# A change to a kernel

A Trainium2 kernel in Tile for eight cores. Each change is traced through the code before it is run; then its result is given, and at the end why.

## The inputs

From the reference program:

~~~python
D_MODEL = 1024
BATCH = 1
SEQ = 2048
DEPTH = 2
DEC_BATCH = 1
DEC_SEQ = 512
PAST_LEN = 128
MIX_WIDTH = D_MODEL
POOL_WIDTH = MIX_WIDTH // 2
ATTN_WIDTH = MIX_WIDTH - POOL_WIDTH
POOL_WINDOWS = (2, 4, 8, 16)
N_POOL_GROUPS = len(POOL_WINDOWS)
POOL_GROUP_DIM = POOL_WIDTH // N_POOL_GROUPS
DIFF_HEAD_DIM = 64
N_HEADS = ATTN_WIDTH // (2 * DIFF_HEAD_DIM)
V_HEAD_DIM = 2 * DIFF_HEAD_DIM
ROPE_THETA = 10000.0
Q_BLOCK = 128
NORM_EPS = 1e-6
SUBLN_EPS = 1e-5
IN_WIDTH = 2 * POOL_WIDTH + 4 * ATTN_WIDTH
SPLIT_POINTS = (POOL_WIDTH, 2 * POOL_WIDTH, 2 * POOL_WIDTH + ATTN_WIDTH,
                2 * POOL_WIDTH + 2 * ATTN_WIDTH, 2 * POOL_WIDTH + 3 * ATTN_WIDTH)
kernel_name = "hybrid_pool_diffattn_encoder"
_drawn_inputs = setup_float32
def setup_float32(seed: int = 0) -> dict:
    key = jax.random.key(0)
    ks = jax.random.split(key, 14)
    f32 = jnp.float32
    return {
        "x_prompt": jax.random.normal(ks[0], (BATCH, SEQ, D_MODEL), f32),
        "x_sample": jax.random.normal(ks[1], (DEC_BATCH, DEC_SEQ, D_MODEL), f32),
        "pre_norm_g": 1.0 + 0.02 * jax.random.normal(ks[2], (DEPTH, D_MODEL), f32),
        "w_in": jax.random.normal(ks[3], (DEPTH, D_MODEL, IN_WIDTH), f32) * D_MODEL ** -0.5,
        "pool_w": jax.random.normal(ks[4], (DEPTH, N_POOL_GROUPS, POOL_GROUP_DIM, POOL_GROUP_DIM), f32) * POOL_GROUP_DIM ** -0.5,
        "pool_scale": 1.0 + 0.02 * jax.random.normal(ks[5], (DEPTH, POOL_WIDTH), f32),
        "lambda_q1": 0.1 * jax.random.normal(ks[6], (DEPTH, DIFF_HEAD_DIM), f32),
        "lambda_k1": 0.1 * jax.random.normal(ks[7], (DEPTH, DIFF_HEAD_DIM), f32),
        "lambda_q2": 0.1 * jax.random.normal(ks[8], (DEPTH, DIFF_HEAD_DIM), f32),
        "lambda_k2": 0.1 * jax.random.normal(ks[9], (DEPTH, DIFF_HEAD_DIM), f32),
        "subln_g": 1.0 + 0.02 * jax.random.normal(ks[10], (DEPTH, V_HEAD_DIM), f32),
        "w_out": jax.random.normal(ks[11], (DEPTH, MIX_WIDTH, D_MODEL), f32) * MIX_WIDTH ** -0.5,
        "post_norm_g": 1.0 + 0.02 * jax.random.normal(ks[12], (DEPTH, D_MODEL), f32),
    }
def setup_float32(seed=0):
    import zlib
    import numpy as np
    out = dict(_drawn_inputs(seed))
    spreads = {}
    factors = {'pool_scale': 3.444, 'lambda_q2': 2.851, 'subln_g': 3.72, 'post_norm_g': 2.752}
    for name, (base, spread) in spreads.items():
        noise = np.random.default_rng([zlib.crc32(name.encode()), seed]).standard_normal(out[name].shape)
        drawn = base * np.exp(spread * noise) if base else spread * noise
        out[name] = __import__('jax').numpy.asarray(drawn.astype(out[name].dtype))
    for name, factor in factors.items():
        out[name] = (out[name] * factor).astype(out[name].dtype)
    return out
def setup_inputs():
    return {k: jnp.asarray(v).astype(jnp.bfloat16) for k, v in setup_float32(0).items()}
~~~

## The kernel

This version passes the check below.

~~~python
import math
from collections import deque
import ml_dtypes
import numpy as np
import concourse.bass as bass
from concourse import mybir
F32 = mybir.dt.float32
BF16 = mybir.dt.bfloat16
I32 = mybir.dt.int32
ACT = mybir.ActivationFunctionType
ALU = mybir.AluOpType
AX = mybir.AxisListType
D = 1024
DEPTH = 2
H = 4
TP = 256
TS = 64
TOK = TP + TS
VW = 516
GROUPS = [list(range(8))]
ROWS = {0: 128, 1: 128, 2: 64}
ZLO, ZHI = 1e-26, 1e26
LN_EPS, SUB_EPS = 1e-6, 1e-5
def input_shard_spec():
    ranks = ("core_a", "core_b", "hbm")
    return {"x_prompt": (None, ranks, None), "x_sample": (None, ranks, None)}
def _tables():
    inv = (10000.0 ** (-np.arange(0, 64, 2, dtype=np.float32) / np.float32(64))).astype(np.float32)
    dims = np.arange(128) % 32
    cs = np.zeros((8, 128, 2, TOK), np.float32)
    cnt = np.zeros((8, 4, TOK), np.float32)
    for r in range(8):
        pos = np.concatenate([r * TP + np.arange(TP), r * TS + np.arange(TS)]).astype(np.float32)
        ang = inv[dims][:, None] * pos[None, :]
        cs[r, :, 0] = np.cos(ang)
        cs[r, :, 1] = np.sin(ang)
        for g in range(4):
            w = 2 << g
            for lo_, n, s, t0 in ((0, TP, 2048, r * TP), (TP, TS, 512, r * TS)):
                t = t0 + np.arange(n)
                lo = np.clip(t - w // 2, 0, s)
                hi = np.clip(t - w // 2 + w, 0, s)
                cnt[r, g, lo_:lo_ + n] = 1.0 / (hi - lo)
    rot = np.zeros((128, 128), np.float32)
    for m in range(128):
        if m % 64 < 32:
            rot[m + 32, m] = -1.0
        else:
            rot[m - 32, m] = 1.0
    blk = np.zeros((128, 2), np.float32)
    blk[:64, 0] = 1.0
    blk[64:, 1] = 1.0
    consts = np.concatenate([rot, np.eye(128, dtype=np.float32), blk], axis=1)
    return cs, cnt, consts
class _Kernel:
    CH = {"A": (128, 320), "B": (0, 128)}
    def __init__(self, tc, ins, outs):
        self.tc, self.nc, self.ins, self.outs = tc, tc.nc, ins, outs
        cs, cnt, cm = _tables()
        self.cs_d = self.nc.inline_tensor(cs)
        self.cnt_d = self.nc.inline_tensor(cnt.astype(ml_dtypes.bfloat16))
        self.cm_d = self.nc.inline_tensor(cm.astype(ml_dtypes.bfloat16))
    def load_consts(self):
        nc, ins, pool = self.nc, self.ins, self.const
        self.x = pool.tile([128, 3, D], BF16, name="x")
        nc.sync.dma_start(out=self.x[:, 1, :], in_=ins["x_prompt"][0, 128:256, :])
        nc.sync.dma_start(out=self.x[0:64, 2, :], in_=ins["x_sample"][0, :, :])
        nc.sync.dma_start(out=self.x[:, 0, :], in_=ins["x_prompt"][0, 0:128, :])
        rows = pool.tile([32, 128], BF16, name="rows")
        cb = pool.tile([128, 258], BF16, name="cb")
        nc.scalar.dma_start(out=cb[:], in_=self.cm_d[:, :])
        self.rot, self.ident = cb[:, 0:128], cb[:, 128:256]
        nc.scalar.dma_start(out=rows[0:16, :], in_=ins["pre_norm_g"].rearrange("l (a b) -> (l a) b", b=128))
        nc.scalar.dma_start(out=rows[16:24, :], in_=ins["pool_scale"].rearrange("l (a b) -> (l a) b", b=128))
        nc.scalar.dma_start(out=rows[24:26, :], in_=ins["subln_g"][:, :])
        self.w = {}
        self.load_w(0, ("k",))
        self.gpid = nc.gpsimd.partition_id()
        self.cs = pool.tile([128, 2, TOK], F32, name="cs")
        nc.gpsimd.dma_start(out=self.cs[:], in_=self.cs_d[bass.ds(self.gpid, 1), :, :, :].rearrange("o p a t -> p (o a) t"))
        self.load_w(0, ("v", "q", "u"))
        pg = self.ps_pj.tile([128, 32], BF16, name="pg", tag="pj")
        self.nhalf = pool.tile([128, 1], F32, name="nhalf")
        nc.vector.memset(self.nhalf[:], -0.5)
        self.qz = pool.tile([128, H, 2, TOK], BF16, name="qz")
        nc.vector.memset(self.qz[:], 0.0)
        self.vl = pool.tile([128, 3, VW], BF16, name="vl")
        nc.vector.memset(self.vl[:], 1.0)
        self.ea = pool.tile([128, 10, 128], BF16, name="ea")
        nc.vector.memset(self.ea[:], 0.0)
        self.rz = pool.tile([128, DEPTH, 3, H, 2], F32, name="rz")
        nc.vector.memset(self.rz[:], 1.0)
        warm = self.ps_av.tile([128, 512], F32, name="warm", tag="av")
        for i in range(10):
            nc.tensor.matmul(warm[:], self.qz[:, 0, 0, 0:128], self.qz[:, 0:4, 0, 0:128], start=True, stop=True)
        nc.tensor.transpose(pg[:, 0:26], rows[0:26, :], self.ident[0:26, 0:26])
        self.gv = pool.tile([128, 32], F32, name="gv")
        nc.vector.tensor_copy(self.gv[:, 0:26], pg[:, 0:26])
    def late_consts(self):
        nc, ins, pool = self.nc, self.ins, self.const
        lam4 = self.work.tile([128, 4, DEPTH * 64], BF16, name="lam4", tag="tt")
        for i, n in enumerate(("lambda_q1", "lambda_k1", "lambda_q2", "lambda_k2")):
            nc.sync.dma_start(out=lam4[:, i, :], in_=ins[n][:, :].rearrange("l d -> (l d)").partition_broadcast(128))
        self.cnt = pool.tile([128, 4, TOK], BF16, name="cnt")
        nc.gpsimd.dma_start(out=self.cnt[:], in_=self.cnt_d[bass.ds(self.gpid, 1), :, :].rearrange("o g t -> (o g t)").partition_broadcast(128))
        self.pw = pool.tile([128, DEPTH, 4, 128], BF16, name="pw")
        nc.sync.dma_start(out=self.pw[:], in_=ins["pool_w"].rearrange("l g c d -> c l g d"))
        self.load_postg(0)
        self.subg = pool.tile([128, DEPTH], F32, name="subg")
        prod = self.work.tile([128, 2, DEPTH, 64], F32, name="lprod", tag="tt")
        nc.vector.tensor_tensor(prod[:, 0], lam4[:, 0, :].rearrange("p (l d) -> p l d", l=DEPTH), lam4[:, 1, :].rearrange("p (l d) -> p l d", l=DEPTH), op=ALU.mult)
        nc.vector.tensor_tensor(prod[:, 1], lam4[:, 2, :].rearrange("p (l d) -> p l d", l=DEPTH), lam4[:, 3, :].rearrange("p (l d) -> p l d", l=DEPTH), op=ALU.mult)
        ls = pool.tile([128, 2, DEPTH], F32, name="ls")
        nc.vector.reduce_sum(ls[:], prod[:], axis=AX.X)
        le = pool.tile([128, 2, DEPTH], F32, name="le")
        nc.scalar.activation(le[:], ls[:], ACT.Exp)
        self.nlam = pool.tile([128, DEPTH], F32, name="nlam")
        nc.vector.tensor_tensor(self.nlam[:], le[:, 1], le[:, 0], op=ALU.subtract)
        for l in range(DEPTH):
            li = 0.8 - 0.6 * math.exp(-0.3 * l)
            nc.vector.tensor_scalar(self.nlam[:, l:l + 1], self.nlam[:, l:l + 1], -li, None, op0=ALU.add)
            nc.vector.tensor_scalar(self.subg[:, l:l + 1], self.gv[:, 24 + l:25 + l], 0.5 * (1.0 - li), None, op0=ALU.mult)
        self.pscale = pool.tile([128, DEPTH * 4], F32, name="pscale")
        nc.vector.tensor_scalar(self.pscale[:], self.gv[:, 16:24], 0.5, None, op0=ALU.mult)
    def load_postg(self, l):
        self.postg = self.const.tile([128, D], BF16, name="postg", tag="postg")
        self.nc.sync.dma_start(out=self.postg[:], in_=self.ins["post_norm_g"][l, :].partition_broadcast(128))
    def load_w(self, l, names, after=None):
        nc, ins = self.nc, self.ins
        cols = {"u": 0, "zp": 512, "q": 1024, "k": 1536, "v": 2048, "za": 2560}
        for n in names:
            t = self.wpool.tile([128, 8, 512], BF16, name="w_" + n, tag="w", bufs=6)
            if n in ("o0", "o1"):
                c = 512 * int(n[1])
                src = ins["w_out"][l, :, c:c + 512]
            else:
                src = ins["w_in"][l, :, cols[n]:cols[n] + 512]
            d = nc.sync.dma_start(out=t[:], in_=src.rearrange("(k p) n -> p k n", p=128))
            if after is not None:
                self.tc.add_manual_dep(d.ins, after.ins.name, mybir.DependencyInfo(mybir.DependencyClass.Sync, mybir.DependencyReason.DATA), reason="exchange first")
            self.w[n] = t
    def fill(self, us):
        if self.hold > 0:
            self.hold -= us + 0.55
            return
        self.debt += us
        while self.debt > 0 and self.fq:
            c = self.step(self.fq, True)
            self.debt = self.debt - c if c >= 0 else 0
    def step(self, q, stream=False):
        try:
            c = next(q[0])
        except StopIteration:
            q.popleft()
            return 0.0
        if c >= 0:
            return c
        if stream:
            self.hold = -c
            return -1.0
        w = -c
        while w > 0 and self.fq2:
            w -= max(0.0, self.step(self.fq2))
        return 0.0
    def drain(self):
        self.hold = self.debt = 0
        while self.fq:
            self.step(self.fq)
    def drain2(self):
        while self.fq2:
            self.step(self.fq2)
        self.flush_pend()
    def run(self, *gens):
        for g in gens:
            self.fq.append(g)
        self.drain()
    def rstd(self, out, mean, eps, part=None):
        eng = self.nc.gpsimd
        if part is None:
            eng.tensor_scalar(out, mean, eps, None, op0=ALU.add)
        else:
            eng.tensor_scalar(out, mean, eps, part, op0=ALU.add, op1=ALU.add)
        eng.tensor_tensor(out, out, self.nhalf[0:out.shape[0], :], op=ALU.pow)
    def square(self, src, m, acc):
        junk = self.work.tile([128, 512], BF16, name="junk", tag="junk")
        self.nc.scalar.activation(junk[0:m], src, ACT.Square, scale=1.0 / 32.0, accum_out=acc)
    def start_norms(self):
        nc, x = self.nc, self.x
        for t in (1, 2, 0):
            m = ROWS[t]
            rs = self.small.tile([128, 1], F32, name="prs", bufs=6)
            ms = self.small.tile([128, 2], F32, name="ms")
            junk = self.work.tile([128, D], BF16, name="junk0", tag="h")
            if t == 2:
                nc.vector.tensor_tensor_reduce(junk[0:m], x[0:m, t, :], x[0:m, t, :], 1.0 / D, 0.0, op0=ALU.mult, op1=ALU.add, accum_out=ms[0:m, 0:1])
            else:
                nc.scalar.activation(junk[0:m], x[0:m, t, :], ACT.Square, scale=1.0 / 32.0, accum_out=ms[0:m, 0:1])
            self.rstd(rs[0:m], ms[0:m, 0:1], LN_EPS)
            self.prs[t] = rs
    def prenorm(self, l, t):
        nc = self.nc
        m = ROWS[t]
        h = self.work.tile([128, D], BF16, name="h", tag="h")
        nc.vector.tensor_scalar(h[0:m], self.x[0:m, t, :], self.prs[t][0:m], None, op0=ALU.mult)
        yield -0.4
        pt = self.ps_pj.tile([128, 8, 128], BF16, name="pt", tag="pj")
        for k in range(8):
            nc.tensor.transpose(pt[:, k, 0:m], h[0:m, k * 128:(k + 1) * 128], self.ident[0:m, 0:m])
        a, b = t * 128, t * 128 + m
        g = self.gv[:, 8 * l:8 * l + 8]
        for k in range(5, 8):
            nc.scalar.mul(self.hT[:, k, a:b], pt[:, k, 0:m], g[:, k:k + 1])
        nc.vector.tensor_tensor(self.hT[:, 0:5, a:b], pt[:, 0:5, 0:m], g[:, 0:5].unsqueeze(2).to_broadcast([128, 5, m]), op=ALU.mult)
        if t == 2:
            nc.vector.tensor_copy(self.hT[:, :, 320:384], self.hT[:, :, 256:320])
        yield -0.8
    def proj(self, n, j, a, b):
        if self.y:
            self.flush_pend()
        ps = self.ps_pj.tile([128, TOK], F32, name="p" + n, tag="pj")[:, 0:b - a]
        for k in range(8):
            self.nc.tensor.matmul(ps, self.w[n][:, k, j * 128:(j + 1) * 128], self.hT[:, k, a:b], start=(k == 0), stop=(k == 7))
            if k == 3:
                self.flush_pend()
            if k % 2 and k < 7:
                yield (b - a) / 975.0
        return ps
    def flush_pend(self):
        if self.pend is not None:
            f, self.pend = self.pend, None
            f()
    def rope1(self, n, j, a, b):
        nc = self.nc
        w = b - a
        ps = yield from self.proj(n, j, a, b)
        kb = self.work.tile([128, TOK], BF16, name="kb", bufs=3)[:, 0:w]
        nc.scalar.copy(kb, ps)
        t1 = self.work.tile([128, TOK], F32, name="t1", tag="f320", bufs=4)[:, 0:w]
        nc.vector.tensor_tensor(t1, ps, self.cs[:, 0, a:b], op=ALU.mult)
        return kb, t1
    def rope2(self, kb, t1, a, b, dsts):
        nc = self.nc
        w = b - a
        pr = self.ps_pj.tile([128, TOK], F32, name="pr", tag="pj")[:, 0:w]
        nc.tensor.matmul(pr, self.rot, kb, start=True, stop=True)
        t2 = self.work.tile([128, TOK], F32, name="t2", tag="f320", bufs=4)[:, 0:w]
        nc.vector.tensor_tensor(t2, pr, self.cs[:, 1, a:b], op=ALU.mult)
        r = None
        for p, lo, hi, d in dsts:
            r = nc.vector.tensor_tensor(d, t1[p, lo - a:hi - a], t2[p, lo - a:hi - a], op=ALU.add)
        return r
    def roped(self, n, a, b, dsts, after=None):
        for h in range(H):
            kb, t1 = yield from self.rope1(n, h, a, b)
            def rest(h=h, kb=kb, t1=t1):
                self.rope2(kb, t1, a, b, dsts(h))
                if h == H - 1 and after is not None:
                    after()
            self.pend = rest
            yield (b - a) / 975.0
    def gather(self, every, mine, stream):
        with self.tc.collective(replica_groups=GROUPS, shared_outs=[every], sems=1, stream=stream + self.sfx) as cc:
            (recv,) = cc.sems
            cc.remote_dma_broadcast_einops(every, mine, remote_sem=recv, repeat="R p f -> S p R f")
            cc.wait_inc(recv, 16, acquire=[every])
    def layer_tiles(self):
        self.hT = self.lay.tile([128, 8, 384], BF16, name="hT")
        self.u = self.lay.tile([128, 4, TOK + 32], BF16, name="u")
        self.ed = self.lay.tile([128, 128], BF16, name="ed")
    def span(self, chunks):
        return min(self.CH[c][0] for c in chunks), max(self.CH[c][1] for c in chunks)
    def k_part(self, chunks):
        a, b = self.span(chunks)
        kl = {c: self.lay.tile([128, H, self.CH[c][1] - self.CH[c][0]], BF16, name="kl" + c) for c in chunks}
        self.kl = kl
        yield from self.roped("k", a, b, lambda h: [(slice(0, 128), *self.CH[c], kl[c][:, h, :]) for c in chunks], lambda: self.k_gather(chunks[0]))
    def k_gather(self, c):
        w = self.CH[c][1] - self.CH[c][0]
        self.kt[c] = self.big.tile([128, 8, H, w], BF16, name="kt" + c, bufs=2 if c == "A" else 1)
        self.gather(self.kt[c][:].rearrange("p r h t -> p r (h t)"), self.kl[c][:].rearrange("p h t -> p (h t)"), "k" + c)
    def v_part(self, c):
        nc = self.nc
        for t in ((1, 2) if c == "A" else (0,)):
            ps = self.ps_pj.tile([128, 512], F32, name="pv", tag="pj")
            for k in range(8):
                nc.tensor.matmul(ps[:], self.hT[:, k, t * 128:(t + 1) * 128], self.w["v"][:, k, :], start=(k == 0), stop=(k == 7))
                if k == 1:
                    self.flush_pend()
                if k % 2 and k < 7:
                    yield 0.52
            self.v_last = nc.scalar.copy(self.vl[:, t, :].rearrange("p (h e) -> p h e", h=H)[:, :, 0:128], ps[:].rearrange("p (h e) -> p h e", h=H))
            yield 0.52
        n = 2 if c == "A" else 1
        self.va[c] = self.big.tile([128, 8, n * VW], BF16, name="va" + c, bufs=n)
        self.gather(self.va[c][:], self.vl[:, 1:3, :].rearrange("p t f -> p (t f)") if c == "A" else self.vl[:, 0, :], "v" + c)
    def fix_k(self):
        self.kts = self.lay.tile([128, H, 8, TS], BF16, name="kts")
        self.nc.vector.tensor_copy(self.kts[:].rearrange("p h r t -> p r h t"), self.kt["A"][:, :, :, 128:192])
    def fix_v(self):
        va = self.va["A"]
        self.nc.vector.tensor_copy(va[64:128, 0:8:2, VW:], va[64:128, 1:8:2, VW:])
    def q_part(self, chunks):
        a, b = self.span(chunks)
        yield from self.roped("q", a, b, lambda h: [(slice(64 * c, 64 * c + 64), a, b, self.qz[64 * c:64 * c + 64, h, c, a:b]) for c in range(2)])
    def u_part(self, chunks):
        nc = self.nc
        a, b = self.span(chunks)
        for g in range(4):
            ps = yield from self.proj("u", g, a, b)
            hi = min(b, TP)
            nc.scalar.copy(self.u[:, g, 8 + a:8 + hi], ps[:, 0:hi - a])
            if b > TP:
                nc.scalar.copy(self.u[:, g, 24 + TP:24 + TP + TS], ps[:, TP - a:b - a])
            yield (b - a) / 975.0
    def edges(self):
        ed = self.ed[:].rearrange("p (g s e) -> p g s e", g=4, s=4)
        for i, o in enumerate((8, TP, 24 + TP, 16 + TP + TS)):
            self.nc.vector.tensor_copy(ed[:, :, i, :], self.u[:, :, o:o + 8])
        self.gather(self.ea[:, 1:9, :], self.ed[:], "e")
    def halos(self):
        eng, ea = self.nc.gpsimd, self.ea
        eg = lambda d, i: ea[:, bass.ds(self.gpid + d, 1), :].rearrange("p o (g s e) -> p (o g) s e", g=4, s=4)[:, :, i, :]
        eng.tensor_copy(self.u[:, :, 0:8], eg(0, 1))
        eng.tensor_copy(self.u[:, :, 8 + TP:16 + TP], eg(2, 0))
        eng.tensor_copy(self.u[:, :, 16 + TP:24 + TP], eg(0, 3))
        eng.tensor_copy(self.u[:, :, 24 + TOK:32 + TOK], eg(2, 2))
    def pool(self, l):
        nc, u = self.nc, self.u
        self.halos()
        yield 0.0
        n = TOK + 32
        df = self.work.tile([128, 4, TOK], BF16, name="df", bufs=1)
        cur, off, step = u, 0, 1
        for g in range(4):
            nxt = self.work.tile([128, 4 - g, n], BF16, name="s%d" % g, tag="s%d" % (g % 2), bufs=1)
            n -= step
            nc.vector.tensor_tensor(nxt[:, :, 0:n], cur[:, off:, 0:n], cur[:, off:, step:step + n], op=ALU.add)
            w = 2 << g
            for a, b, k in ((0, TP, 8), (TP, TOK, 24)):
                o = a + k - w // 2
                nc.vector.tensor_tensor(df[:, g, a:b], nxt[:, 0, o:o + b - a], self.cnt[:, g, a:b], op=ALU.mult)
            cur, off, step = nxt, 1, step * 2
            yield 0.0
        for a, b, k in ((0, TP, 8), (TP, TOK, 24)):
            nc.vector.tensor_tensor(df[:, :, a:b], df[:, :, a:b], u[:, :, a + k:b + k], op=ALU.subtract)
        self.df = df
        yield 0.0
    def pool_mix(self, l):
        nc, df = self.nc, self.df
        self.flush_pend()
        for g in range(4):
            ps = self.ps_pj.tile([128, TOK], F32, name="po", tag="pj")
            nc.tensor.matmul(ps[:], self.pw[:, l, g, :], df[:, g, :], start=True, stop=True)
            nc.vector.scalar_tensor_tensor(self.mix[:, g, :], ps[:], self.pscale[:, 4 * l + g:4 * l + g + 1], self.szp[:, g, :], op0=ALU.mult, op1=ALU.mult)
            yield 0.16
    def silu(self, n):
        nc = self.nc
        out = self.lay.tile([128, 4, TOK], BF16, name="s" + n)
        setattr(self, "s" + n, out)
        for j in range(4):
            ps = yield from self.proj(n, j, 0, TOK)
            th = self.work.tile([128, TOK], F32, name="th", tag="f320", bufs=4)
            nc.scalar.activation(th[:], ps, ACT.Tanh, scale=0.5)
            nc.vector.scalar_tensor_tensor(out[:, j, :], th[:], 1.0, ps, op0=ALU.add, op1=ALU.mult)
            yield TOK / 975.0
    def finish_head(self, l, h, t, av):
        nc = self.nc
        m = ROWS[t]
        r = self.rz[0:m, l, t, h, :]
        nc.vector.reciprocal(r, av[0:m, :, 128])
        o1 = self.work.tile([128, 128], F32, name="o1")
        nc.vector.tensor_scalar(o1[0:m], av[0:m, 1, 0:128], r[:, 1:2], self.nlam[0:m, l:l + 1], op0=ALU.mult, op1=ALU.mult)
        o = self.work.tile([128, 128], F32, name="o", bufs=3)
        nc.vector.scalar_tensor_tensor(o[0:m], av[0:m, 0, 0:128], r[:, 0:1], o1[0:m], op0=ALU.mult, op1=ALU.add)
        ms = self.small.tile([128, 1], F32, name="ms2")
        jk = self.work.tile([128, 128], BF16, name="jk")
        nc.vector.tensor_tensor_reduce(jk[0:m], o[0:m], o[0:m], 1.0 / 128.0, 0.0, op0=ALU.mult, op1=ALU.add, accum_out=ms[0:m])
        rs = self.small.tile([128, 1], F32, name="rs2")
        self.rstd(rs[0:m], ms[0:m], SUB_EPS)
        def tail():
            on = self.work.tile([128, 128], BF16, name="on", bufs=12)
            nc.vector.tensor_scalar(on[0:m], o[0:m], rs[0:m], None, op0=ALU.mult)
            self.on[h, t] = on
        self.later.append([2, tail])
    def tick(self, all=False):
        for e in list(self.later):
            e[0] -= 1
            if all or e[0] <= 0:
                e[1]()
                self.later.remove(e)
    def mixin(self, l, t, heads):
        nc = self.nc
        m = ROWS[t]
        self.flush_pend()
        lo, n = heads[0], len(heads)
        while any((h, t) not in self.on for h in heads):
            self.tick()
        pt = self.ps_pj.tile([128, 4, 128], BF16, name="pm", tag="pj")
        for h in heads:
            nc.tensor.transpose(pt[:, h - lo, 0:m], self.on.pop((h, t))[0:m, :], self.ident[0:m, 0:m])
        s = slice(t * 128, t * 128 + m)
        nc.vector.scalar_tensor_tensor(self.mix[:, 4 + lo:4 + lo + n, s], pt[:, 0:n, 0:m], self.subg[:, l:l + 1], self.sza[:, lo:lo + n, s], op0=ALU.mult, op1=ALU.mult)
        yield -0.5
    def units(self, ts):
        for t in ts:
            for h in range(H):
                if t == 2:
                    yield t, h, 0, True
                else:
                    for i in range(8):
                        yield t, h, i, i == 7
    def scores(self, u):
        nc = self.nc
        t, h, i, _ = u
        sc = self.ps_sc.tile([128, 512], F32, name="sc", tag="sc")
        if t == 2:
            for j in range(4):
                nc.tensor.matmul(sc[:, j * 128:(j + 1) * 128], self.kts[:, h, 2 * j:2 * j + 2, :].rearrange("p r t -> p (r t)"), self.qz[:, h, :, TP:TOK], start=True, stop=True)
        else:
            for e in range(2):
                k = self.kt["AB"[i // 4]][:, 2 * (i % 4) + e, h, 0:128]
                nc.tensor.matmul(sc[:, e * 256:(e + 1) * 256], k, self.qz[:, h, :, t * 128:(t + 1) * 128], start=True, stop=True)
        pt = self.work.tile([128, 512], BF16, name="pT", bufs=4)
        nc.scalar.activation(pt[:], sc[:], ACT.Exp, scale=0.125)
        return pt
    def values(self, u, pt):
        nc = self.nc
        t, h, i, last = u
        if t == 2:
            av = self.ps_av.tile([128, 2, 129], F32, name="av", tag="av")
            for j in range(4):
                for c in range(2):
                    nc.tensor.matmul(av[0:64, c, :], pt[:, j * 128 + c * 64:j * 128 + c * 64 + 64], self.va["A"][:, 2 * j, VW + h * 129:VW + h * 129 + 129], start=(j == 0 and c == 0), stop=(j == 3), skip_group_check=True)
            return av
        if i == 0:
            self.av = self.ps_av.tile([128, 2, 129], F32, name="av", tag="av")
        for e in range(2):
            va = self.va["AB"[i // 4]][:, 2 * (i % 4) + e, h * 129:h * 129 + 129]
            for c in range(2):
                nc.tensor.matmul(self.av[:, c, :], pt[:, e * 256 + c * 128:e * 256 + c * 128 + 128], va, start=(i == 0 and e == 0 and c == 0), stop=(i == 7 and e == 1), skip_group_check=True)
        return self.av
    def stream(self, l, ts, pace, hooks):
        us = list(self.units(ts))
        pts = [self.scores(us[0]), self.scores(us[1])]
        for n, u in enumerate(us):
            if n + 2 < len(us):
                pts.append(self.scores(us[n + 2]))
            self.fill(pace[u[0]])
            av = self.values(u, pts[n])
            self.tick()
            if u[3]:
                self.finish_head(l, u[1], u[0], av)
                if (u[0], u[1]) in hooks:
                    hooks[u[0], u[1]]()
    def out_mm(self, t, ks):
        m = ROWS[t]
        if ks[0] == 0:
            self.y[t] = [None, None]
        for n in range(2):
            if ks[0] == 0:
                self.y[t][n] = self.ps_pj.tile([128, 512], F32, name="y", tag="pj")
            for i, k in enumerate(ks):
                self.nc.tensor.matmul(self.y[t][n][0:m], self.mix[:, k, t * 128:t * 128 + m], self.w["o%d" % n][:, k, :], start=(k == 0), stop=(k == 7))
                if i % 2:
                    yield 0.52
            if ks[-1] == 7:
                if n == 0:
                    self.oms[t] = self.small.tile([128, 2], F32, name="oms")
                self.square(self.y[t][n][0:m], m, self.oms[t][0:m, n:n + 1])
    def out_norm(self, l, t):
        nc, x = self.nc, self.x
        m = ROWS[t]
        rs = self.small.tile([128, 1], F32, name="rs")
        self.rstd(rs[0:m], self.oms[t][0:m, 1:2], LN_EPS, self.oms[t][0:m, 0:1])
        yield -1.8
        last = l + 1 == DEPTH
        for n in range(2):
            s = slice(512 * n, 512 * n + 512)
            tt = self.work.tile([128, 512], F32, name="tt")
            nc.vector.scalar_tensor_tensor(tt[0:m], self.y[t][n][0:m], rs[0:m], self.postg[0:m, s], op0=ALU.mult, op1=ALU.mult)
            nc.vector.tensor_tensor(x[0:m, t, s], tt[0:m], x[0:m, t, s], op=ALU.add)
            if last:
                self.final(t, n)
            if n == 0:
                yield -1.2
        del self.y[t]
        yield -1.2
        if not last:
            prs = self.small.tile([128, 1], F32, name="prs", bufs=6)
            pms = self.small.tile([128, 2], F32, name="pms")
            self.prs[t] = prs
            for n in range(2):
                self.square(x[0:m, t, 512 * n:512 * n + 512], m, pms[0:m, n:n + 1])
            self.rstd(prs[0:m], pms[0:m, 1:2], LN_EPS, pms[0:m, 0:1])
            yield -2.0
    def outproj(self, l, t):
        yield from self.mixin(l, t, range(H))
        yield from self.out_mm(t, range(8))
        yield from self.out_norm(l, t)
    def out_early(self, l, t):
        yield from self.mixin(l, t, range(H - 1))
        yield from self.out_mm(t, range(7))
    def out_late(self, l, t):
        yield from self.mixin(l, t, [H - 1])
        yield from self.out_mm(t, [7])
        yield from self.out_norm(l, t)
    def final(self, t, n):
        m = ROWS[t]
        s = slice(512 * n, 512 * n + 512)
        fin = self.wpool.tile([128, 8, 512], BF16, name="fin", tag="w", bufs=6)
        self.gather(fin[0:m], self.x[0:m, t, s], "f%d" % n)
        if t < 2:
            dst = self.outs[0][0, :, s].rearrange("(r t p) d -> p t r d", r=8, t=2)[:, t]
        else:
            dst = self.outs[1][0, :, s].rearrange("(r p) d -> p r d", r=8)
        self.nc.sync.dma_start(out=dst, in_=fin[0:m])
    def body(self):
        tc = self.tc
        self.sfx = ""
        self.fq, self.fq2, self.later, self.hold, self.debt = deque(), deque(), [], 0, 0
        self.kt, self.va, self.on, self.prs, self.y, self.oms = {}, {}, {}, {}, {}, {}
        self.pend = None
        eng = mybir.EngineType
        with tc.sbuf_pool(name="const", bufs=1) as self.const, tc.sbuf_pool(name="wts", bufs=1) as self.wpool, \
                tc.sbuf_pool(name="lay", bufs=1) as self.lay, tc.sbuf_pool(name="big", bufs=1) as self.big, \
                tc.sbuf_pool(name="work", bufs=2) as self.work, tc.sbuf_pool(name="small", bufs=4) as self.small, \
                tc.psum_pool(name="pj", bufs=3) as self.ps_pj, tc.psum_pool(name="sc", bufs=3) as self.ps_sc, \
                tc.psum_pool(name="av", bufs=2) as self.ps_av, tc.manual_schedule(engines={eng.PE, eng.Activation, eng.DVE}):
            self.load_consts()
            self.layer_tiles()
            self.start_norms()
            self.run(self.prenorm(0, 1), self.prenorm(0, 2), self.prenorm(0, 0))
            self.run(self.k_part("AB"), self.v_part("A"))
            self.k_gather("B")
            self.run(self.v_part("B"), self.u_part("AB"))
            self.edges()
            self.load_w(0, ("zp", "za"), after=self.v_last)
            self.run(self.q_part("AB"))
            self.fix_k()
            self.flush_pend()
            self.late_consts()
            for l in range(DEPTH):
                last = l + 1 == DEPTH
                self.mix = self.lay.tile([128, 8, TOK], BF16, name="mix")
                self.load_w(l, ("o0", "o1"))
                self.fix_v()
                self.fq.extend((self.silu("zp"), self.pool(l), self.silu("za"), self.pool_mix(l), self.outproj(l, 2)))
                def after1(l=l, last=last):
                    self.fq.append(self.outproj(l, 1))
                    if not last:
                        self.fq.append(self.next_a(l + 1))
                hooks = {(1, H - 1): after1, (0, H - 2): lambda l=l: self.fq.append(self.out_early(l, 0))}
                self.stream(l, (2, 1, 0), {2: 0.5, 1: 0.5, 0: 0.5}, hooks)
                self.drain()
                if last:
                    self.run(self.out_late(l, 0))
                else:
                    self.fq2.extend((self.q_part("A"), self.u_part("A")))
                    self.run(self.out_late(l, 0))
                    self.load_w(l + 1, ("zp", "za"))
                    self.load_postg(l + 1)
                    self.run(self.prenorm(l + 1, 0))
                    self.flush_pend()
                    self.run(self.k_part("B"), self.v_part("B"))
                    self.drain2()
                    self.run(self.u_part("B"))
                    self.edges()
                    self.run(self.q_part("B"))
                    self.fix_k()
                    self.flush_pend()
    def next_a(self, l):
        self.load_w(l, ("k", "v", "q", "u"))
        self.layer_tiles()
        yield from self.prenorm(l, 2)
        yield from self.prenorm(l, 1)
        yield from self.k_part("A")
        yield from self.v_part("A")
def kernel(tc, ins, outs):
    _Kernel(tc, ins, outs).body()
~~~

## The check

Each version is built for the chip and then run in the instruction-level simulator with its race detector on. The run must end, and the outputs must be finite and agree with the reference within bounds. A version can fail by a data race, a semaphore race, a deadlock, NaN or inf, wrong values, a read of memory that it has not written, or a refusal by the build. The simulator fills memory that was never written with NaN and refuses most reads of bytes that still belong to an earlier tile. Tile gives a tile its slot at its first write; tiles of one tag take their slots in the order in which the code first writes them, while other ready work may be reordered; a deadlock over slots is found when the kernel is built. The race detector takes semaphore waits and drains, with what follows from them, as order. Queue order serves between TensorE's matmuls and transposes, except in the row-tile case below; on another engine it does not order a compute instruction's write after an earlier compute instruction's read, whatever the distance. It also counts as data races, when nothing orders them, two engines on one PSUM bank and 32-partition quadrant, reads included; two matmuls from different row tiles of one tiling mode into one bank and quadrant; and two Pool instructions in which different Q7 cores both read or both write the same 16 partitions, the cores being counted from each operand's start partition. A wait on an engine's compute instruction covers its earlier compute instructions. Most reads of SBUF or PSUM bytes last written under another tensor's name are refused, padding included.

## Change 1, to the kernel above

~~~diff
--- before.py
+++ after.py
@@ -66,22 +66,24 @@
         nc.sync.dma_start(out=self.x[:, 1, :], in_=ins["x_prompt"][0, 128:256, :])
         nc.sync.dma_start(out=self.x[0:64, 2, :], in_=ins["x_sample"][0, :, :])
         nc.sync.dma_start(out=self.x[:, 0, :], in_=ins["x_prompt"][0, 0:128, :])
-        rows = pool.tile([32, 128], BF16, name="rows")
+        rows = pool.tile([16, 128], BF16, name="rows")
+        nc.sync.dma_start(out=rows[:], in_=ins["pre_norm_g"].rearrange("l (a b) -> (l a) b", b=128))
         cb = pool.tile([128, 258], BF16, name="cb")
-        nc.scalar.dma_start(out=cb[:], in_=self.cm_d[:, :])
+        nc.sync.dma_start(out=cb[:], in_=self.cm_d[:, :])
         self.rot, self.ident = cb[:, 0:128], cb[:, 128:256]
-        nc.scalar.dma_start(out=rows[0:16, :], in_=ins["pre_norm_g"].rearrange("l (a b) -> (l a) b", b=128))
-        nc.scalar.dma_start(out=rows[16:24, :], in_=ins["pool_scale"].rearrange("l (a b) -> (l a) b", b=128))
-        nc.scalar.dma_start(out=rows[24:26, :], in_=ins["subln_g"][:, :])
         self.w = {}
         self.load_w(0, ("k",))
-        self.gpid = nc.gpsimd.partition_id()
+        gpid = nc.gpsimd.partition_id()
+        self.vpid = nc.vector.partition_id()
         self.cs = pool.tile([128, 2, TOK], F32, name="cs")
-        nc.gpsimd.dma_start(out=self.cs[:], in_=self.cs_d[bass.ds(self.gpid, 1), :, :, :].rearrange("o p a t -> p (o a) t"))
-        self.load_w(0, ("v", "q", "u"))
-        pg = self.ps_pj.tile([128, 32], BF16, name="pg", tag="pj")
+        nc.gpsimd.dma_start(out=self.cs[:], in_=self.cs_d[bass.ds(gpid, 1), :, :, :].rearrange("o p a t -> p (o a) t"))
+        self.gpid = gpid
+        self.load_w(0, ("v", "q", "u", "zp"))
+        pg = self.ps_pj.tile([128, 16], BF16, name="pg", tag="pj")
         self.nhalf = pool.tile([128, 1], F32, name="nhalf")
         nc.vector.memset(self.nhalf[:], -0.5)
+        first = pool.tile([128, 1], F32, name="first")
+        nc.scalar.activation(first[:], self.nhalf[:], ACT.Exp)
         self.qz = pool.tile([128, H, 2, TOK], BF16, name="qz")
         nc.vector.memset(self.qz[:], 0.0)
         self.vl = pool.tile([128, 3, VW], BF16, name="vl")
@@ -93,11 +95,18 @@
         warm = self.ps_av.tile([128, 512], F32, name="warm", tag="av")
         for i in range(10):
             nc.tensor.matmul(warm[:], self.qz[:, 0, 0, 0:128], self.qz[:, 0:4, 0, 0:128], start=True, stop=True)
-        nc.tensor.transpose(pg[:, 0:26], rows[0:26, :], self.ident[0:26, 0:26])
-        self.gv = pool.tile([128, 32], F32, name="gv")
-        nc.vector.tensor_copy(self.gv[:, 0:26], pg[:, 0:26])
+        nc.tensor.transpose(pg[:], rows[:], self.ident[0:16, 0:16])
+        self.gv = pool.tile([128, 16], F32, name="gv")
+        nc.vector.tensor_copy(self.gv[:], pg[:])
     def late_consts(self):
         nc, ins, pool = self.nc, self.ins, self.const
+        rows = pool.tile([10, 128], BF16, name="rows2")
+        nc.sync.dma_start(out=rows[0:8, :], in_=ins["pool_scale"].rearrange("l (a b) -> (l a) b", b=128))
+        nc.sync.dma_start(out=rows[8:10, :], in_=ins["subln_g"][:, :])
+        pg = self.ps_pj.tile([128, 10], BF16, name="pg2", tag="pj")
+        nc.tensor.transpose(pg[:], rows[:], self.ident[0:10, 0:10])
+        gs = pool.tile([128, 10], F32, name="gs")
+        nc.vector.tensor_copy(gs[:], pg[:])
         lam4 = self.work.tile([128, 4, DEPTH * 64], BF16, name="lam4", tag="tt")
         for i, n in enumerate(("lambda_q1", "lambda_k1", "lambda_q2", "lambda_k2")):
             nc.sync.dma_start(out=lam4[:, i, :], in_=ins[n][:, :].rearrange("l d -> (l d)").partition_broadcast(128))
@@ -119,9 +128,9 @@
         for l in range(DEPTH):
             li = 0.8 - 0.6 * math.exp(-0.3 * l)
             nc.vector.tensor_scalar(self.nlam[:, l:l + 1], self.nlam[:, l:l + 1], -li, None, op0=ALU.add)
-            nc.vector.tensor_scalar(self.subg[:, l:l + 1], self.gv[:, 24 + l:25 + l], 0.5 * (1.0 - li), None, op0=ALU.mult)
+            nc.vector.tensor_scalar(self.subg[:, l:l + 1], gs[:, 8 + l:9 + l], 0.5 * (1.0 - li), None, op0=ALU.mult)
         self.pscale = pool.tile([128, DEPTH * 4], F32, name="pscale")
-        nc.vector.tensor_scalar(self.pscale[:], self.gv[:, 16:24], 0.5, None, op0=ALU.mult)
+        nc.vector.tensor_scalar(self.pscale[:], gs[:, 0:8], 0.5, None, op0=ALU.mult)
     def load_postg(self, l):
         self.postg = self.const.tile([128, D], BF16, name="postg", tag="postg")
         self.nc.sync.dma_start(out=self.postg[:], in_=self.ins["post_norm_g"][l, :].partition_broadcast(128))
@@ -140,35 +149,46 @@
                 self.tc.add_manual_dep(d.ins, after.ins.name, mybir.DependencyInfo(mybir.DependencyClass.Sync, mybir.DependencyReason.DATA), reason="exchange first")
             self.w[n] = t
     def fill(self, us):
-        if self.hold > 0:
-            self.hold -= us + 0.55
-            return
         self.debt += us
-        while self.debt > 0 and self.fq:
-            c = self.step(self.fq, True)
-            self.debt = self.debt - c if c >= 0 else 0
-    def step(self, q, stream=False):
+        spent = 0.55
+        while self.debt > 0:
+            c = None
+            if self.fq and self.hold <= 0 and not self.mid:
+                c = self.step(self.fq)
+                if c is not None and c < 0:
+                    self.hold = -c
+                    c = None
+            if c is None:
+                if not self.fq2:
+                    self.debt = 0
+                    break
+                c = self.step2()
+                self.hold -= c
+            self.debt -= c
+        self.hold -= spent
+    def step2(self):
+        c = self.step(self.fq2)
+        self.mid = self.open
+        return c
+    def step(self, q):
         try:
-            c = next(q[0])
+            return next(q[0])
         except StopIteration:
             q.popleft()
             return 0.0
-        if c >= 0:
-            return c
-        if stream:
-            self.hold = -c
-            return -1.0
-        w = -c
-        while w > 0 and self.fq2:
-            w -= max(0.0, self.step(self.fq2))
-        return 0.0
     def drain(self):
+        w = max(self.hold, 0)
         self.hold = self.debt = 0
         while self.fq:
-            self.step(self.fq)
+            while (w > 0 and self.fq2) or self.mid:
+                w -= self.step2()
+            self.tick()
+            c = self.step(self.fq)
+            assert c is not None or self.fq2 or self.later
+            w = 0.55 if c is None else max(0.0, -c)
     def drain2(self):
         while self.fq2:
-            self.step(self.fq2)
+            self.step2()
         self.flush_pend()
     def run(self, *gens):
         for g in gens:
@@ -217,6 +237,7 @@
     def proj(self, n, j, a, b):
         if self.y:
             self.flush_pend()
+        self.open = True
         ps = self.ps_pj.tile([128, TOK], F32, name="p" + n, tag="pj")[:, 0:b - a]
         for k in range(8):
             self.nc.tensor.matmul(ps, self.w[n][:, k, j * 128:(j + 1) * 128], self.hT[:, k, a:b], start=(k == 0), stop=(k == 7))
@@ -224,6 +245,7 @@
                 self.flush_pend()
             if k % 2 and k < 7:
                 yield (b - a) / 975.0
+        self.open = False
         return ps
     def flush_pend(self):
         if self.pend is not None:
@@ -233,7 +255,7 @@
         nc = self.nc
         w = b - a
         ps = yield from self.proj(n, j, a, b)
-        kb = self.work.tile([128, TOK], BF16, name="kb", bufs=3)[:, 0:w]
+        kb = self.work.tile([128, TOK], BF16, name="kb", bufs=2)[:, 0:w]
         nc.scalar.copy(kb, ps)
         t1 = self.work.tile([128, TOK], F32, name="t1", tag="f320", bufs=4)[:, 0:w]
         nc.vector.tensor_tensor(t1, ps, self.cs[:, 0, a:b], op=ALU.mult)
@@ -315,11 +337,11 @@
     def edges(self):
         ed = self.ed[:].rearrange("p (g s e) -> p g s e", g=4, s=4)
         for i, o in enumerate((8, TP, 24 + TP, 16 + TP + TS)):
-            self.nc.vector.tensor_copy(ed[:, :, i, :], self.u[:, :, o:o + 8])
+            self.e_last = self.nc.vector.tensor_copy(ed[:, :, i, :], self.u[:, :, o:o + 8])
         self.gather(self.ea[:, 1:9, :], self.ed[:], "e")
     def halos(self):
-        eng, ea = self.nc.gpsimd, self.ea
-        eg = lambda d, i: ea[:, bass.ds(self.gpid + d, 1), :].rearrange("p o (g s e) -> p (o g) s e", g=4, s=4)[:, :, i, :]
+        eng, ea = self.nc.vector, self.ea
+        eg = lambda d, i: ea[:, bass.ds(self.vpid + d, 1), :].rearrange("p o (g s e) -> p (o g) s e", g=4, s=4)[:, :, i, :]
         eng.tensor_copy(self.u[:, :, 0:8], eg(0, 1))
         eng.tensor_copy(self.u[:, :, 8 + TP:16 + TP], eg(2, 0))
         eng.tensor_copy(self.u[:, :, 16 + TP:24 + TP], eg(0, 3))
@@ -347,6 +369,8 @@
         yield 0.0
     def pool_mix(self, l):
         nc, df = self.nc, self.df
+        while "zp" not in self.ready:
+            yield None
         self.flush_pend()
         for g in range(4):
             ps = self.ps_pj.tile([128, TOK], F32, name="po", tag="pj")
@@ -363,6 +387,7 @@
             nc.scalar.activation(th[:], ps, ACT.Tanh, scale=0.5)
             nc.vector.scalar_tensor_tensor(out[:, j, :], th[:], 1.0, ps, op0=ALU.add, op1=ALU.mult)
             yield TOK / 975.0
+        self.ready.add(n)
     def finish_head(self, l, h, t, av):
         nc = self.nc
         m = ROWS[t]
@@ -391,10 +416,10 @@
     def mixin(self, l, t, heads):
         nc = self.nc
         m = ROWS[t]
+        while "za" not in self.ready or any((h, t) not in self.on for h in heads):
+            yield None
         self.flush_pend()
         lo, n = heads[0], len(heads)
-        while any((h, t) not in self.on for h in heads):
-            self.tick()
         pt = self.ps_pj.tile([128, 4, 128], BF16, name="pm", tag="pj")
         for h in heads:
             nc.tensor.transpose(pt[:, h - lo, 0:m], self.on.pop((h, t))[0:m, :], self.ident[0:m, 0:m])
@@ -439,19 +464,17 @@
             for c in range(2):
                 nc.tensor.matmul(self.av[:, c, :], pt[:, e * 256 + c * 128:e * 256 + c * 128 + 128], va, start=(i == 0 and e == 0 and c == 0), stop=(i == 7 and e == 1), skip_group_check=True)
         return self.av
-    def stream(self, l, ts, pace, hooks):
+    def stream(self, l, ts, pace):
         us = list(self.units(ts))
         pts = [self.scores(us[0]), self.scores(us[1])]
         for n, u in enumerate(us):
             if n + 2 < len(us):
                 pts.append(self.scores(us[n + 2]))
-            self.fill(pace[u[0]])
+            self.fill(pace)
             av = self.values(u, pts[n])
             self.tick()
             if u[3]:
                 self.finish_head(l, u[1], u[0], av)
-                if (u[0], u[1]) in hooks:
-                    hooks[u[0], u[1]]()
     def out_mm(self, t, ks):
         m = ROWS[t]
         if ks[0] == 0:
@@ -484,7 +507,7 @@
             if n == 0:
                 yield -1.2
         del self.y[t]
-        yield -1.2
+        yield -1.2 if t == 0 else -2.5
         if not last:
             prs = self.small.tile([128, 1], F32, name="prs", bufs=6)
             pms = self.small.tile([128, 2], F32, name="pms")
@@ -519,7 +542,7 @@
         self.sfx = ""
         self.fq, self.fq2, self.later, self.hold, self.debt = deque(), deque(), [], 0, 0
         self.kt, self.va, self.on, self.prs, self.y, self.oms = {}, {}, {}, {}, {}, {}
-        self.pend = None
+        self.pend, self.ready, self.mid, self.open = None, set(), False, False
         eng = mybir.EngineType
         with tc.sbuf_pool(name="const", bufs=1) as self.const, tc.sbuf_pool(name="wts", bufs=1) as self.wpool, \
                 tc.sbuf_pool(name="lay", bufs=1) as self.lay, tc.sbuf_pool(name="big", bufs=1) as self.big, \
@@ -534,7 +557,7 @@
             self.k_gather("B")
             self.run(self.v_part("B"), self.u_part("AB"))
             self.edges()
-            self.load_w(0, ("zp", "za"), after=self.v_last)
+            self.load_w(0, ("za",), after=self.e_last)
             self.run(self.q_part("AB"))
             self.fix_k()
             self.flush_pend()
@@ -544,19 +567,16 @@
                 self.mix = self.lay.tile([128, 8, TOK], BF16, name="mix")
                 self.load_w(l, ("o0", "o1"))
                 self.fix_v()
-                self.fq.extend((self.silu("zp"), self.pool(l), self.silu("za"), self.pool_mix(l), self.outproj(l, 2)))
-                def after1(l=l, last=last):
-                    self.fq.append(self.outproj(l, 1))
-                    if not last:
-                        self.fq.append(self.next_a(l + 1))
-                hooks = {(1, H - 1): after1, (0, H - 2): lambda l=l: self.fq.append(self.out_early(l, 0))}
-                self.stream(l, (2, 1, 0), {2: 0.5, 1: 0.5, 0: 0.5}, hooks)
+                self.ready.clear()
+                self.fq2.extend((self.silu("zp"), self.silu("za")))
+                self.fq.extend((self.late(10), self.pool(l), self.pool_mix(l), self.outproj(l, 2), self.outproj(l, 1)))
+                if not last:
+                    self.fq.append(self.next_a(l + 1))
+                self.fq.append(self.out_early(l, 0))
+                self.stream(l, (2, 1, 0), 0.5)
                 self.drain()
-                if last:
-                    self.run(self.out_late(l, 0))
-                else:
-                    self.fq2.extend((self.q_part("A"), self.u_part("A")))
-                    self.run(self.out_late(l, 0))
+                self.run(self.out_late(l, 0))
+                if not last:
                     self.load_w(l + 1, ("zp", "za"))
                     self.load_postg(l + 1)
                     self.run(self.prenorm(l + 1, 0))
@@ -568,6 +588,8 @@
                     self.run(self.q_part("B"))
                     self.fix_k()
                     self.flush_pend()
+    def late(self, us):
+        yield -us
     def next_a(self, l):
         self.load_w(l, ("k", "v", "q", "u"))
         self.layer_tiles()
@@ -575,5 +597,6 @@
         yield from self.prenorm(l, 1)
         yield from self.k_part("A")
         yield from self.v_part("A")
+        self.fq2.extend((self.u_part("A"), self.q_part("A")))
 def kernel(tc, ins, outs):
     _Kernel(tc, ins, outs).body()
~~~

### Trace

1. Hunks in order.
- load_consts: `rows` becomes [16,128]; cb and rows load on sync; `self.vpid` on VectorE; w_zp loads early; `pg` and `gv` narrow to 16 columns; new tile `first` with an Exp.
- late_consts: `rows2` [10,128], `pg2` (tag pj), `gs` [128,10]; subg and pscale read gs.
- fill/step/drain: new step2, `mid` and `open`.
- proj sets open; kb goes from bufs=3 to 2; edges records e_last; halos move from Pool to VectorE.
- pool_mix and mixin yield None until ready; silu adds to ready; the stream hooks are removed.
- The za load waits on e_last; silus go to fq2, the rest to fq behind late(10).
- next_a ends by queueing u_part("A") and q_part("A") on fq2.

2. Constants. rows is fully written by one DMA of 2·8=16 rows. `transpose(pg[:], rows[:], ident[0:16,0:16])` gives [128,16] bf16, the input dtype. prenorm reads gv[:, 8l:8l+8], at most column 15, so it stays inside. rows2 is filled by rows 0:8 and 8:10; the transpose starts at partition 0. pscale reads gs 0:8 and subg reads gs 8 and 9, all written by the copy. No remaining line reads gv past 15. `first` reads nhalf after its memset and nobody reads `first`. Space: rows2 256 bytes, gs and first at most one 128-byte pad each, against kb's loss of 640; the total shrinks.

3. Halos on VectorE. ea is [128,10,128]; indices vpid+0 and vpid+2 span 0..9, in bounds; rows 0 and 9 keep the memset zero. Each operand is one SBUF input, [128,4,8], legal for tensor_copy. Does anything order the remote writes before the reads? gather ends with `cc.wait_inc(recv, 16, acquire=[every])` with every = ea[:,1:9,:], and the Tile dependency on ea carries it to VectorE, as fix_k already reads kt there. u's interior comes from ScalarE, a tracked tile. The offset register now belongs to the engine that uses it.

4. Weight slots, tag w, six. k0→0, v0→1, q0→2, u0→3, zp0→4, za0→5, o0→0, o1→1: the order is unchanged, since zp is still fifth. next_a's k1,v1,q1,u1 take the four slots of q0,u0,zp0,za0, which needs both silus finished. outproj(l,2) precedes next_a in fq and mixin holds it with `while "za" not in self.ready`; zp precedes za in fq2. In layer 1 zp,za take 0,1 after out_late, o0,o1 take the slots of k1,v1, and the six fins take slots that earlier tiles have left. The fins of t=0 come after `out_mm(t,[7])` of t=0. No cycle.

5. The za load waits on e_last, a VectorE copy depending on u_part and w_u, which is earlier on sync. rows2's loads come later in code. No cycle on sync.

6. Does next_a now replace `self.kt["A"]` while t=0 scores of layer 0 still read it? scores looks up self.kt when called, so the order matters. Count units: 4+32+32=68, t=0 from 36. Silu yields 16·0.328=5.25 each; at 0.5 per fill zp, pool_mix (0.64) and za end near fill 22 or 23, while late(10) and the None yields let fq2 work. outproj 2: mixin about 1, out_mm 8·0.52=4.16, about 8 fills, reaching 32. Then fq2 is empty, so a hold falls by only 0.55 per fill: 1.8 takes 4, 1.2 takes 3, 2.5 takes 5, 2.0 takes 4, reaching about 48. outproj 1 needs on for t=1, ready near 38; it runs 1+8+16, to about 73, past 68. next_a therefore runs in drain, after the last scores. Even an error of several fills leaves two prenorms and 3.15 of k_part before the first k_gather. The same count protects va["A"] and hT.

7. pj has three slots. Can y (two), ps and pr overlap? out_early and out_late hold y[0] while fq2 runs u_part and q_part. `if self.y: self.flush_pend()` emits pr before the next ps is first written; the previous ps has been read by kb and t1. Peak is three. Could fq start y while an fq2 projection is half done? fill requires `not self.mid`, and drain loops `or self.mid`; mid is refreshed from open after each step2. fq's own k_part sets open, but yields positive values, so step2 is not called then (w = 0 in drain). mixin's pt with y held: it flushes first, and no ps is open. Closed by the mid test.

8. kb at two: the pending rest reads one; proj flushes it at k==3 (or earlier), before the next `nc.scalar.copy(kb, ps)`. At most one unread kb exists. f320 at four holds t1, t2 and th similarly. on has 12 slots for the 12 (h,t) pairs.

9. None loops in drain: tick runs every pass, so later empties within two passes and on(3,0) appears; the assertion sees later nonempty until then. pool_mix's None cannot occur there, since zp finished long before. fq2 is nonempty whenever mid is true.

10. Layer turn. next_a's layer_tiles replaces self.hT and self.u; pool(l) and both silus ran earlier in code. u_part("A") and q_part("A") start after v_part("A"), with qz columns 128:320 no longer needed, the t=1 and t=2 scores being emitted. drain2 finishes them before u_part("B") and edges, so u is complete at `self.edges()`. pend: k_part("B") is preceded by flush_pend; each proj flushes before a new pend is set, so none is overwritten. k_gather("A") fires from v_part's flush with self.kl still A.

11. Weighing. No fault met. The riskiest new access is the reordered next_a against the live self.kt["A"], closed by the hold count of step 6 and the place of next_a behind outproj(l, 1); next is pj under y, closed by `if self.y: self.flush_pend()` with mid. The forecast is a pass, the residual risk being in unseen builder handling of a VectorE register offset.

Verdict before the run: it passes the check (chance of passing: 85 in 100).

### Result

The version passed the check.

## Why change 1 passed

A near version deadlocked:

~~~text
concourse.bass_interp.DeadlockException: Deadlock detected!
Tile postg_1889 (needed by I-1890, InstDMACopy from kernel.py::136) is waiting for a slot of tag 'postg' (without tag= or offset=, a tile's tag is its name) of pool 'const' (bufs=1); all of that tag's slots are held by postg_525.
Tile w_zp_1885 (needed by I-1886, InstDMACopy from kernel.py::147) is waiting for a slot of tag 'w' of pool 'wts' (bufs=6); all of that tag's slots are held by w_k_1578, w_o0_544, w_o1_546, w_q_1582, w_u_1584, w_v_1580.
Tile pm_1751 (needed by I-1752, InstMatmult from kernel.py::422) is waiting for a slot of tag 'pj' of pool 'pj' (bufs=3); all of that tag's slots are held by pu_1728, y_1735, y_1743.
[cut]
~~~

From that version to this one:

~~~diff
--- before.py
+++ after.py
@@ -154,5 +154,5 @@
         while self.debt > 0:
             c = None
-            if self.fq and self.hold <= 0:
+            if self.fq and self.hold <= 0 and not self.mid:
                 c = self.step(self.fq)
                 if c is not None and c < 0:
@@ -163,11 +163,12 @@
                     self.debt = 0
                     break
-                c = self.step(self.fq2)
-                if c is None or c < 0:
-                    self.debt = 0
-                    break
+                c = self.step2()
                 self.hold -= c
             self.debt -= c
         self.hold -= spent
+    def step2(self):
+        c = self.step(self.fq2)
+        self.mid = self.open
+        return c
     def step(self, q):
         try:
@@ -180,6 +181,6 @@
         self.hold = self.debt = 0
         while self.fq:
-            while w > 0 and self.fq2:
-                w -= max(0.0, self.step(self.fq2) or 0.0)
+            while (w > 0 and self.fq2) or self.mid:
+                w -= self.step2()
             self.tick()
             c = self.step(self.fq)
@@ -188,5 +189,5 @@
     def drain2(self):
         while self.fq2:
-            self.step(self.fq2)
+            self.step2()
         self.flush_pend()
     def run(self, *gens):
@@ -237,4 +238,5 @@
         if self.y:
             self.flush_pend()
+        self.open = True
         ps = self.ps_pj.tile([128, TOK], F32, name="p" + n, tag="pj")[:, 0:b - a]
         for k in range(8):
@@ -244,4 +246,5 @@
             if k % 2 and k < 7:
                 yield (b - a) / 975.0
+        self.open = False
         return ps
     def flush_pend(self):
@@ -540,5 +543,5 @@
         self.fq, self.fq2, self.later, self.hold, self.debt = deque(), deque(), [], 0, 0
         self.kt, self.va, self.on, self.prs, self.y, self.oms = {}, {}, {}, {}, {}, {}
-        self.pend, self.ready = None, set()
+        self.pend, self.ready, self.mid, self.open = None, set(), False, False
         eng = mybir.EngineType
         with tc.sbuf_pool(name="const", bufs=1) as self.const, tc.sbuf_pool(name="wts", bufs=1) as self.wpool, \
~~~

The tightest place is tag `pj`, with three slots, while `self.y` holds two of them for t=0.

In layer 0, `next_a` ends by queueing `u_part("A")`. `out_early`'s `mixin` then yields -0.5, so `drain` spends 0.5 on `fq2`. Each step costs 192/975 = 0.197, so three steps end the budget at the k == 5 yield, with `pu` unfinished.

The near version stopped there: `while w > 0 and self.fq2`. Its ids fit. After pu_1728 there is room for six matmuls before y_1735, for seven before y_1743, and for seven more before pm_1751. `out_late` then wants `pm`, while pu_1728, y_1735 and y_1743 hold all three slots. The matmuls that would finish `pu` come later in the code, and TensorE is under `manual_schedule`, so nothing frees a slot. The waits of postg_1889 and w_zp_1885 likely follow from this.

Here `while (w > 0 and self.fq2) or self.mid` takes a fourth step. It issues k = 6 and 7, then the copies, and `self.open = False` clears `mid` through `step2`. Only then is `y` written, so `pm` finds a slot. The rule, that on an engine under `manual_schedule` slots held for its later code block an earlier tile when they are all of that tag's slots, comes from the message read with the code.

On a chip. No chip run of this version is shown, and a pass in the simulator leaves that open.

The trace in hindsight. The forecast was right. Step 7 decided it: it asked whether `y` could start while an `fq2` projection is half done, and closed that with "`or self.mid`" and the refresh of `mid` from `open`. The near version's message is exactly that case.

Recounted: a silu costs 16·0.328 = 5.25, `out_mm` 8·0.52 = 4.16, and the holds 4+3+5+4 = 16 fills, so `next_a` starts past unit 68, in `drain`. Layer 1's `k_part("A")` costs 16·0.197 = 3.15.

The result settles step 11's doubt over the VectorE register offset, for the build and the simulator. Step 6 is a count by hand; its fill numbers were not run separately.

To carry over. When two generator queues share a small PSUM tag and one engine keeps code order, check every place where the scheduler can leave a projection half issued. Count the slots then held before the other queue's next tile.
